# A change to a kernel

A Trainium2 kernel in Tile. Each change is traced through the code before it is run; then its result is given, and at the end why.

## The inputs

From the reference program:

~~~python
D_MODEL = 2048
BATCH = 1
SEQ = 512
DEPTH = 1
HEAD_DIM = 64
A_HEADS = 8
A_WIDTH = A_HEADS * HEAD_DIM
DILATED_PAIRS = ((128, 1), (512, 4), (2048, 16))
B_WIDTH = 512
CONV_WIDTH = 31
C_Q_HEADS = 16
C_KV_HEADS = 2
C_WIDTH = C_Q_HEADS * HEAD_DIM
C_WINDOW = 128
MIX_WIDTH = A_WIDTH + B_WIDTH + C_WIDTH
IN_WIDTHS = (A_WIDTH, A_WIDTH, A_WIDTH,
             B_WIDTH, B_WIDTH,
             C_WIDTH, C_KV_HEADS * HEAD_DIM, C_KV_HEADS * HEAD_DIM)
IN_WIDTH = sum(IN_WIDTHS)
D_FF = -(-(8 * D_MODEL) // (3 * 256)) * 256
BLOCK = 128
EPS = 1e-6
kernel_name = "hybrid_dilated_conformer_swa_sink_block"
_drawn_inputs = setup_inputs
def setup_inputs(seed: int = 0) -> dict:
    key = jax.random.key(seed)
    ks = jax.random.split(key, 17)
    f32 = jnp.float32
    nrm = lambda k, shp: jax.random.normal(k, shp, dtype=f32)
    return {
        "x": nrm(ks[0], (BATCH, SEQ, D_MODEL)),
        "norm1_g": 1.0 + 0.02 * nrm(ks[1], (DEPTH, D_MODEL)),
        "w_in": nrm(ks[2], (DEPTH, D_MODEL, IN_WIDTH)) * D_MODEL ** -0.5,
        "a_q_g": 1.0 + 0.02 * nrm(ks[3], (DEPTH, HEAD_DIM)),
        "a_k_g": 1.0 + 0.02 * nrm(ks[4], (DEPTH, HEAD_DIM)),
        "conv_w": nrm(ks[5], (DEPTH, CONV_WIDTH, B_WIDTH)) * CONV_WIDTH ** -0.5,
        "conv_b": 0.02 * nrm(ks[6], (DEPTH, B_WIDTH)),
        "conv_ln_g": 1.0 + 0.02 * nrm(ks[7], (DEPTH, B_WIDTH)),
        "conv_ln_b": 0.02 * nrm(ks[8], (DEPTH, B_WIDTH)),
        "c_q_g": 1.0 + 0.02 * nrm(ks[9], (DEPTH, HEAD_DIM)),
        "c_k_g": 1.0 + 0.02 * nrm(ks[10], (DEPTH, HEAD_DIM)),
        "c_sinks": 0.5 * nrm(ks[11], (DEPTH, C_Q_HEADS)),
        "w_out": nrm(ks[12], (DEPTH, MIX_WIDTH, D_MODEL)) * MIX_WIDTH ** -0.5,
        "norm2_g": 1.0 + 0.02 * nrm(ks[13], (DEPTH, D_MODEL)),
        "w_gate": nrm(ks[14], (DEPTH, D_MODEL, D_FF)) * D_MODEL ** -0.5,
        "w_up": nrm(ks[15], (DEPTH, D_MODEL, D_FF)) * D_MODEL ** -0.5,
        "w_down": nrm(ks[16], (DEPTH, D_FF, D_MODEL)) * D_FF ** -0.5,
    }
def setup_inputs(seed=0):
    import zlib
    import numpy as np
    out = dict(_drawn_inputs(seed))
    spreads = {}
    factors = {'norm1_g': 6.191,
     'a_q_g': 8.0,
     'a_k_g': 8.0,
     'conv_b': 17.287,
     'conv_ln_g': 35.366,
     'conv_ln_b': 36.42,
     'c_q_g': 8.0,
     'c_k_g': 8.0,
     'c_sinks': 200.0,
     'norm2_g': 12.438}
    for name, (base, spread) in spreads.items():
        noise = np.random.default_rng([zlib.crc32(name.encode()), seed]).standard_normal(out[name].shape)
        drawn = base * np.exp(spread * noise) if base else spread * noise
        out[name] = __import__('jax').numpy.asarray(drawn.astype(out[name].dtype))
    for name, factor in factors.items():
        out[name] = (out[name] * factor).astype(out[name].dtype)
    return out
~~~

## The kernel

This version passes the check below. Parts that the changes do not touch are left out, as marked.

~~~python
from collections import defaultdict
from contextlib import ExitStack
import concourse.bass as bass
import concourse.tile as tile
from concourse import mybir
from concourse._compat import with_exitstack
from concourse.masks import make_identity
F32 = mybir.dt.float32
F32R = mybir.dt.float32r
I32 = mybir.dt.int32
AF = mybir.ActivationFunctionType
ALU = mybir.AluOpType
P = 128
T = 512
NT = T // P
D = 2048
KT = D // P
HD = 64
HALF = (slice(0, HD), slice(HD, 2 * HD))
EPS = 1e-6
BIG = -1.0e30
NF = 44
F_CHUNKS = [44]
N_IN = 30
HEAD4 = 4
TAPS = 31
NB = 4
OUT_ORDER = (list(range(16)), [n + o for n in range(6) for o in (0, 8)] + [6, 7, 14, 15])
TAP_TICKS = 1.72
SQ, VD, TD, EV = 3, 4, 2, 1
C_TICKS = (1, 6, 2, 2, 2, 2, 5, 1, 3)
A_TICKS = (0, 8, 2, 1, 3, 1, 3, 1, 2)
PROJ = ("bu0 bg0 bu1 bg1 cv ck cq0 bu2 cq3 cq1 cq5 bu3 cq2 bg2 cq7 "
        "bg3 ak2 cq4 ak0 av0 cq6 aq0 ak1 av1 aq1 av2 aq2 ak3 av3 aq3").split()
ROWS = "c0 c1 c2 c4 c5 c3 c7 c6 a0 a1 b2 b1 b0 b3 a2 a3".split()
N_SLOTS = 75
RAW_PLAIN = "22b sb 21 22a 11 sa 12".split()
RAW_BUFS = 7
RAW_EARLY = 5
SPLIT_BUFS = 3
X_AHEAD = 8
SPLIT_AHEAD = 2
ORDER = (5, 1, 7, 6, 2, 4, 3)
TH = T // 2
NJ = KT // 2
NP = NF // 2
GU_ORDER = [*range(1, 5), *range(6, NP), 0, 5]
STAY = (0, 5)
_A = [0, 0, 0, 0, 1, 2, 3, 4]
_B = [n + 5 for n in range(8)]
_C = [n + 13 for n in range(8)]
DOWN = [(n, *w) for ab in (zip(_A, _B), zip(_B, _C)) for n, w in enumerate(ab)]
DOWN += [(0, 13, 18), *((n, 13 + n, NP + _A[n]) for n in (3, 2, 1, 4, 5, 6, 7)), (0, 18, NP)]
FROM = [min(w[1] for w in DOWN[t:]) for t in range(len(DOWN))]
UP_TO = [max(end, 21 if n == 0 and 13 <= first else 0) for n, first, end in DOWN]
UP_TO = [max(UP_TO[:t + 1]) for t in range(len(DOWN))]
LAST = {n: t for t, (n, _, _) in enumerate(DOWN)}
FIRST = {n: t for t, (n, _, _) in reversed([*enumerate(DOWN)])}
LAID = (5, 7, 6, 4, 3, 1, 2)
C_G1, C_G2, C_CW, C_CB, C_LG, C_LB, C_QK, C_SINK, C_ALL = 0, 16, 32, 156, 160, 164, 168, 172, 188
class Ticks:
    def __init__(self):
        self.now = 0
        self.due = defaultdict(list)
    def after(self, n, fn, *args):
        self.due[self.now + n].append((fn, args))
    def tick(self):
        for fn, args in self.due.pop(self.now, []):
            fn(*args)
        self.now += 1
    def drain(self):
        while self.due:
            self.tick()
class Heads(dict):
    def __init__(self, shared):
        super().__init__()
        self.shared = shared
    def __missing__(self, key):
        return self.shared[key]
@with_exitstack
def kernel_body(ctx: ExitStack, tc: tile.TileContext, xT, wi, wo, wgu, wd, cst_in, outT):
    nc = tc.nc
    cp = ctx.enter_context(tc.tile_pool(name="consts", bufs=1))
    wp = ctx.enter_context(tc.tile_pool(name="weights", bufs=1))
    sp = ctx.enter_context(tc.tile_pool(name="slots", bufs=N_SLOTS))
    ctx.enter_context(tc.manual_schedule())
    psum = {}
    def open_banks(**pools):
        if psum:
            psum.pop("stack").close()
        psum["stack"] = ctx.enter_context(ExitStack())
        for name, bufs in pools.items():
            psum[name] = psum["stack"].enter_context(
                tc.tile_pool(name=f"{name}{len(pools)}", bufs=bufs, space=bass.MemoryType.PSUM))
    open_banks(banks=8)
    ticks = Ticks()
    def slot(name, dt=F32, cols=T):
        return sp.tile([P, cols], dt, name=name, tag="s")
    def bank(name, cols=T):
        return psum["banks"].tile([P, cols], F32, name=name, tag="b")
    units = [wi[0][:, :T], wi[0][:, T:]] + [wi[u] for u in range(1, 2 * N_IN)]
    units += [wo[2 * n + half] for half in range(2) for n in OUT_ORDER[half]]
    entries, works = [], []
    sums = defaultdict(list)
    first_sum = []
    raws, held = {}, {}
    def take(buf, key, n=1024):
        assert buf not in held
        held[buf] = key
        raws[key] = (wp.tile([P, 1024], F32, name=f"w{key}", tag=f"raw{buf}", bufs=1), n)
        return raws[key][0]
    def drop(key):
        for buf in [b for b, k in held.items() if k == key]:
            held.pop(buf)
        return raws.pop(key)
    for u, unit in enumerate(units):
        entries.append((RAW_PLAIN[u % RAW_BUFS], u, [unit]))
        works.append((u, True, nc.vector))
    def group(name, m, n, blocks):
        key = {k: (k, name) for k in ("11", "12", "21", "22", "s")}
        for k in ("21", "22", "11", "12"):
            entries.append((k + "ab"[m] if k == "22" else k, key[k], blocks[k]))
        u = len(works)
        def add(to, a, b, last=None):
            def go():
                if to == a:
                    out = raws[key[to]][0]
                else:
                    out = take("s" + "ab"[m], key[to], n)
                nc.gpsimd.tensor_add(out[:, :n], raws[key[a]][0][:, :n], raws[key[b]][0][:, :n])
                if last:
                    drop(key[last])
            return go
        sums[u - 4].append(add("s", "21", "22"))
        sums[u - 3].append(add("21", "21", "11"))
# ... lines 136 to 139 left out
    for p in GU_ORDER:
        for m in range(2):
            group(f"{'gu'[m]}{p}", m, 1024, {f"{i + 1}{k + 1}": [wgu[4 * (p + i * NP) + 2 * m + k]]
                                             for i in range(2) for k in range(2)})
    def down_block(n, half, first, end):
        parts = [(first, min(end, NP)), (0, end - NP)] if first < NP else [(first - NP, end - NP)]
        return [bass.AP(tensor=wd.tensor, offset=wd.offset + (n * P * NF + half * NP + a) * P,
                        ap=[[NF * P, P], [1, (b - a) * P]]) for a, b in parts if b > a]
    for t, (n, first, end) in enumerate(DOWN):
        group(f"d{t}", t % 2, (end - first) * P, {f"{i + 1}{k + 1}": down_block(n + 8 * i, k, first, end)
                                                  for i in range(2) for k in range(2)})
    splits, nears = {}, {}
    at = {"entry": 0, "split": 0, "use": 0}
    def pump(limit):
        while at["entry"] < len(entries) and len(raws) < limit and entries[at["entry"]][0] not in held:
            buf, key, parts = entries[at["entry"]]
            t, o = take(buf, key, sum(p.shape[-1] for p in parts)), 0
            for part in parts:
                nc.sync.dma_start(t[:, o:o + part.shape[-1]], part)
                o += part.shape[-1]
            at["entry"] += 1
    def near_of(u, t, n):
        if u not in nears:
            nears[u] = psum["high"].tile([P, 1024], F32R, name=f"wn{u}", tag="h")
            nc.scalar.copy(nears[u][:, :n], t[:, :n])
    def split_up_to(i):
        while at["split"] <= min(i, len(works) - 1):
# ... lines 167 to 169 left out
            hi = wp.tile([P, 1024], F32R, name=f"wh{u}", tag="hi", bufs=SPLIT_BUFS)
            lo = wp.tile([P, 1024], F32R, name=f"wl{u}", tag="lo", bufs=SPLIT_BUFS)
            if eng or "high" not in psum:
                eng = eng or nc.vector
                nc.scalar.copy(hi[:, :n], t[:, :n])
                eng.tensor_sub(lo[:, :n], t[:, :n], hi[:, :n].bitcast(F32))
            else:
                near_of(u, t, n)
                near = nears.pop(u)
                nc.scalar.copy(hi[:, :n], t[:, :n])
                nc.vector.tensor_sub(lo[:, :n], t[:, :n], near[:, :n].bitcast(F32))
            splits[u] = (hi, lo)
            at["split"] += 1
    def sums_now():
        for fn in sums.pop(at["use"], ()):
            fn()
    def next_unit(ahead=SPLIT_AHEAD):
        sums_now()
        u = at["use"]
        at["use"] += 1
        split_up_to(u + ahead)
        pump(RAW_EARLY if u < 20 else RAW_BUFS)
        return splits.pop(u)
    def mm3(out, wh, wl, xh, xl, start, stop):
        nc.tensor.matmul(out, wh, xh, start=start, stop=False)
        nc.tensor.matmul(out, wh, xl, start=False, stop=False)
        nc.tensor.matmul(out, wl, xh, start=False, stop=stop)
    cst = cp.tile([P, C_ALL], F32, name="cst")
    nc.scalar.dma_start(cst, cst_in)
    xs = []
    def load_first(k):
        x = slot(f"x{k}")
        nc.sync.dma_start(x, xT[k])
        xs.append(x)
# ... lines 204 to 208 left out
    nhalf = cp.tile([P, 8], F32, name="nhalf")
    nc.vector.memset(nhalf, -0.5)
    early = cp.tile([P, 1], F32, name="early")
    nc.scalar.activation(early, nhalf[:, :1], AF.Square)
    ident = cp.tile([P, P], F32, name="ident")
    make_identity(nc, ident)
    ones = cp.tile([P, 1], F32, name="ones")
    nc.vector.memset(ones, 1.0)
    bones = cp.tile([P, 2], F32, name="bones")
# ... lines 218 to 220 left out
    def col(i):
        return cst[:, i:i + 1]
    def stat_rows(out, src, rhs):
        for i in range(NT):
            nc.tensor.matmul(out[:, i], src[:, i * P:(i + 1) * P], rhs, start=True, stop=True)
    def spread(src4, name, b=None):
        b = bank(name) if b is None else b
        for i in range(NT):
            nc.tensor.transpose(b[:, i * P:(i + 1) * P], src4[:, i:i + 1].to_broadcast([P, P]), ident)
        return b
    def small(name, cols=NT):
        return cp.tile([P, cols], F32, name=name, tag="small", bufs=24)
# ... lines 233 to 235 left out
    gqk = cp.tile([P, 2], F32, name="gqk")
    nsink = cp.tile([P, 16], F32, name="nsink")
    di = slot("di", I32)
    nc.gpsimd.iota(di, pattern=[[-1, T]], base=3 * P, channel_multiplier=1)
    di2 = slot("di2", I32)
    nc.gpsimd.iota(di2[:, :2 * P], pattern=[[-1, 2 * P]], base=P, channel_multiplier=1)
    def masks():
        df, m4, r = slot("df"), slot("m4", I32), slot("r")
        nc.vector.tensor_copy(df, di)
        nc.vector.tensor_single_scalar(m4, di, 3, op=ALU.bitwise_and)
        nc.vector.tensor_scalar(r, m4, 0.0, None, op0=ALU.is_equal)
        nc.vector.scalar_tensor_tensor(mult_a, df, 128.0, r, op0=ALU.is_le, op1=ALU.add)
        nc.vector.tensor_single_scalar(m4, di, 15, op=ALU.bitwise_and)
        nc.vector.tensor_scalar(r, m4, 0.0, None, op0=ALU.is_equal)
        nc.vector.tensor_add(mult_a, mult_a, r)
        nc.vector.scalar_tensor_tensor(mult_a, df, 0.0, mult_a, op0=ALU.is_ge, op1=ALU.mult)
        nc.vector.tensor_scalar(bias_a, mult_a, 0.0, BIG, op0=ALU.is_equal, op1=ALU.mult)
        nc.vector.tensor_copy(df[:, :2 * P], di2[:, :2 * P])
        nc.vector.tensor_scalar(r[:, :2 * P], df[:, :2 * P], 127.0, None, op0=ALU.is_le)
        nc.vector.scalar_tensor_tensor(r[:, :2 * P], df[:, :2 * P], 0.0, r[:, :2 * P], op0=ALU.is_ge, op1=ALU.mult)
        nc.vector.tensor_scalar(bias_c, r[:, :2 * P], 0.0, BIG, op0=ALU.is_equal, op1=ALU.mult)
        for i in range(2):
            nc.vector.scalar_tensor_tensor(gqk[:, i:i + 1], col(C_QK + 2 * i), 8.0, col(C_QK + 2 * i + 1),
                                           op0=ALU.mult, op1=ALU.mult)
        nc.vector.tensor_scalar(nsink, cst[:, C_SINK:C_SINK + 16], -1.0, None, op0=ALU.mult)
    h_hi, h_lo = [], []
    ssum = slot("ssum")
    def scaled(x, g, tag, k):
        hi, lo = slot(f"{tag}h{k}", F32R), slot(f"{tag}l{k}", F32R)
        nc.scalar.activation(hi, x, AF.Copy, scale=g)
        nc.vector.scalar_tensor_tensor(lo, x, g, hi.bitcast(F32), op0=ALU.mult, op1=ALU.subtract)
        return hi, lo
    def add_square(acc, x, k, tag, eng=nc.gpsimd):
        if k == 0:
            nc.scalar.activation(acc, x, AF.Square)
        else:
            sq = slot(f"{tag}{k}")
            nc.scalar.activation(sq, x, AF.Square)
            eng.tensor_add(acc, acc, sq)
    def token_scale(acc, n, name, b=None):
        b = bank(name, NT) if b is None else b
        stat_rows(b[:, :, None], acc, ones)
        v, r = small(name + "v"), small(name + "r")
        nc.vector.tensor_scalar(v, b, 1.0 / n, EPS, op0=ALU.mult, op1=ALU.add)
        nc.gpsimd.tensor_tensor(r, v, nhalf[:, :NT], op=ALU.pow)
        return v, r
    g4 = [bank(f"in{j}") for j in range(HEAD4)]
    h_hl = {}
    for k in range(2):
        h_hl[k] = scaled(xs[k], col(C_G1 + k), "h", k)
        split_up_to(k)
    pump(RAW_EARLY)
    add_square(ssum, xs[0], 0, "sq")
    for k in range(KT):
        if k < 2 or k % 2 == 0:
            wh, wl = next_unit()
            o = 0
        if k + X_AHEAD < KT:
            load_first(k + X_AHEAD)
        if k + 2 < KT:
            h_hl[k + 2] = scaled(xs[k + 2], col(C_G1 + k + 2), "h", k + 2)
        if k + 1 < KT:
            add_square(ssum, xs[k + 1], k + 1, "sq")
        hi, lo = h_hl.pop(k)
        h_hi.append(hi)
        h_lo.append(lo)
        for j in range(HEAD4):
            mm3(g4[j], wh[:, o:o + P], wl[:, o:o + P], hi, lo, k == 0, k == KT - 1)
            o += P
    xs = None
    c64 = cp.tile([P, NT], F32, name="c64")
    r1b = slot("r1b")
    v1, r1 = token_scale(ssum, D, "n1")
    nc.vector.tensor_scalar(c64, v1, HD * EPS, None, op0=ALU.mult)
    masks()
    def project(name):
        b = bank(name)
        for half in range(2):
            wh, wl = next_unit()
            for kk in range(8):
                k = 8 * half + kk
                s = slice(kk * P, (kk + 1) * P)
                mm3(b, wh[:, s], wl[:, s], h_hi[k], h_lo[k], k == 0, k == KT - 1)
                if kk % 2 == 1:
                    ticks.tick()
        return b
    def spread_r1():
        b = spread(r1, "r1s")
        nc.scalar.copy(r1b, b)
    hconv, yconv = {}, {}
    def glu(j, bu, bg):
        t = slot(f"bg{j}")
        nc.vector.tensor_mul(t, bg, r1b)
        nc.scalar.activation(t, t, AF.Sigmoid)
        u = slot(f"bu{j}")
        nc.vector.tensor_mul(u, bu, r1b)
        nc.gpsimd.tensor_mul(u, u, t)
        hconv[j] = u
    def tap(j, i):
        w = TAPS - 1 - i
        c = col(C_CW + j * TAPS + w)
        if i == 0:
            yconv[j] = slot(f"y{j}")
            nc.vector.tensor_scalar(yconv[j], hconv[j], c, col(C_CB + j), op0=ALU.mult, op1=ALU.add)
        else:
            nc.vector.scalar_tensor_tensor(yconv[j][:, i:], hconv[j][:, :T - i], c, yconv[j][:, i:],
                                           op0=ALU.mult, op1=ALU.add)
        if i == TAPS - 1:
            hconv.pop(j)
    ln = {}
    def ln_sum():
        s = slot("lns")
        nc.vector.tensor_add(s, yconv[0], yconv[1])
        nc.vector.tensor_add(s, s, yconv[2])
        nc.vector.tensor_add(s, s, yconv[3])
        ln["s"] = s
    def ln_mean():
        b = bank("lnm", NT)
        stat_rows(b[:, :, None], ln.pop("s"), ones)
        ln["mu"] = small("mu")
        nc.vector.tensor_scalar(ln["mu"], b, 1.0 / 512, None, op0=ALU.mult)
    def ln_center():
        b = spread(ln["mu"], "mus")
        for j in range(NB):
            nc.vector.tensor_sub(yconv[j], yconv[j], b)
    def ln_square():
        ln["s"] = slot("lnv")
        for j in range(NB):
            add_square(ln["s"], yconv[j], j, "lq", nc.vector)
    def ln_var():
        ln["r"] = token_scale(ln.pop("s"), 512, "lv")[1]
    def ln_out(mix):
        b = spread(ln["r"], "lrs")
        for j in range(NB):
            nc.vector.tensor_mul(yconv[j], yconv[j], b)
        for j in range(NB):
            nc.scalar.activation(yconv[j], yconv[j], AF.Silu, bias=col(C_LB + j), scale=col(C_LG + j))
            mix[f"b{j}"] = yconv[j]
    def head_scales(b, name, then):
        raw = slot(name + "raw")
        nc.scalar.copy(raw, b)
        def flip():
            b2 = bank(name + "f")
            for i in range(NT):
                nc.tensor.transpose(b2[:, i * P:(i + 1) * P], raw[:, i * P:(i + 1) * P], ident)
            ticks.after(1, square, b2)
        def square(b2):
            sq = slot(name + "sq")
            nc.scalar.activation(sq, b2, AF.Square)
            ticks.after(1, total, sq)
        def total(sq):
            v = cp.tile([P, NT, 2], F32, name=name + "v", tag="hsv", bufs=3)
            nc.vector.tensor_reduce(v.rearrange("p a b -> p (a b)"), sq.rearrange("p (a b) -> p a b", b=HD),
                                    axis=mybir.AxisListType.X, op=ALU.add)
            nc.vector.tensor_add(v, v, c64[:, :, None].to_broadcast([P, NT, 2]))
            ticks.after(1, power, v)
        def power(v):
            r = cp.tile([P, NT, 2], F32, name=name + "r", tag="hsr", bufs=4)
            nc.gpsimd.tensor_tensor(r, v, nhalf.rearrange("p (a b) -> p a b", b=2), op=ALU.pow)
            then(r)
        ticks.after(SQ, flip)
        return raw
    def do_q(box, b, name):
        def then(r):
            box["rq"] = r
        raw = head_scales(b, name, then)
        box["q at"] = ticks.now + SQ + 4
        q = box["q"] = [slot(f"{name}{h}", F32R) for h in range(2)]
        def high():
            hi = slot(f"{name}hi", F32R)
            nc.scalar.copy(hi, raw)
            ticks.after(1, low, hi)
        def low(hi):
            lo = slot(f"{name}lo", F32R)
            nc.vector.tensor_sub(lo, raw, hi.bitcast(F32))
            for h in range(2):
                nc.sync.dma_start(q[h][HALF[h]].bitcast(F32), hi[HALF[h]].bitcast(F32))
                nc.sync.dma_start(q[h][HALF[1 - h]].bitcast(F32), lo[HALF[h]].bitcast(F32))
        ticks.after(1, high)
    def do_k(box, b, name, gi):
        def then(r):
            ticks.after(2, widen, r)
# ... lines 418 to 420 left out
        def widen(r):
            wide = slot(name + "wide")
            nc.scalar.copy(wide.rearrange("p (a b c) -> p a b c", a=NT, b=2),
                           r[:, :, :, None].to_broadcast([P, NT, 2, HD]))
            ticks.after(1, flip, wide)
        def flip(wide):
            b2 = bank(name + "t")
            for i in range(NT):
                nc.tensor.transpose(b2[:, i * P:(i + 1) * P], wide[:, i * P:(i + 1) * P], ident)
            ticks.after(1, scale, b2)
        def scale(b2):
            for h in range(2):
                both.append(slot(f"{name}{h}"))
                nc.vector.scalar_tensor_tensor(both[h][HALF[h]], raw[HALF[h]], gqk[HALF[h], gi:gi + 1], b2[HALF[h]],
                                               op0=ALU.mult, op1=ALU.mult)
            ticks.after(1, twin)
        def twin():
            for h in range(2):
                nc.sync.dma_start(both[h][HALF[1 - h]], both[h][HALF[h]])
            ticks.after(TD, high)
        def high():
            box["k"] = [(slot(f"{name}h{h}", F32R), slot(f"{name}l{h}", F32R)) for h in range(2)]
            for h in range(2):
                nc.scalar.copy(box["k"][h][0], both[h])
            ticks.after(1, low)
        def low():
            for h, (hi, lo) in enumerate(box["k"]):
                nc.vector.tensor_sub(lo, both[h], hi.bitcast(F32))
    def do_v(box, b, name):
        vs = slot(name + "s")
        nc.vector.tensor_mul(vs, b, r1b)
        def flip():
            b2 = bank(name + "t")
            for i in range(NT):
                nc.tensor.transpose(b2[:, i * P:(i + 1) * P], vs[:, i * P:(i + 1) * P], ident)
            ticks.after(1, high, b2.rearrange("p (a b c) -> p a b c", a=NT, b=2))
        def high(src):
            box["v"] = [slot(f"{name}{h}", F32R).rearrange("p (a b c) -> p a b c", a=NT, b=2) for h in range(2)]
            for h in range(2):
                nc.scalar.copy(box["v"][h][:, :, h], src[:, :, h])
            ticks.after(1, low, src)
        def low(src):
            for h, v in enumerate(box["v"]):
                nc.vector.tensor_sub(v[:, :, 1 - h], src[:, :, h], v[:, :, h].bitcast(F32))
        box["v at"] = ticks.now + VD + 3
        ticks.after(VD, flip)
    UNITS = {
# ... lines 468 to 470 left out
    TBANKS = {
# ... lines 472 to 475 left out
    def attention(kind, box, mix, mi, heads):
# ... lines 477 to 482 left out
        def head(h):
            es = {}
            d = cp.tile([P, 4, NT], F32, name=f"{name}d{h}", tag="soft", bufs=6)
            mx, nm, den, rd = (d[:, i] for i in range(4))
            banks = {}
            def scores(u):
                q = box["q"][h]
                kh, kl = box["k"][h]
                b = banks[u] = bank(f"{name}s{h}{u}")
                for i, k0, n, o in us[u]:
                    qs, ks = slice(i * P, (i + 1) * P), slice(k0, k0 + n)
                    nc.tensor.matmul(b[:, o:o + n], q[:, qs], kh[:, ks], start=True, stop=False)
                    nc.tensor.matmul(b[:, o:o + n], q[:, qs], kl[:, ks], start=False, stop=True)
            def top(u):
                b, rq = banks[u], box["rq"]
                s = slice(us[u][0][0], us[u][-1][0] + 1)
                for i, k0, n, o in reversed(us[u]):
                    nc.vector.tensor_tensor_reduce(b[:, o:o + n], b[:, o:o + n], mask[:, mw - n:],
                                                   op0=ALU.add, op1=ALU.max, scale=1.0, scalar=-3.0e38,
                                                   accum_out=mx[:, i:i + 1])
                nc.vector.scalar_tensor_tensor(nm[:, s], mx[:, s], -1.0, rq[:, s, h], op0=ALU.mult, op1=ALU.mult)
                if kind == "c":
                    nc.vector.tensor_scalar(nm[:, s], nm[:, s], nsink[:, heads[h]:heads[h] + 1], None, op0=ALU.min)
            def exps(u):
                b, rq = banks.pop(u), box["rq"]
                e = es[u] = slot(f"{name}e{h}{u}")
                s = slice(us[u][0][0], us[u][-1][0] + 1)
                for i, k0, n, o in us[u]:
                    acc = dict(accum_out=den[:, i:i + 1]) if kind == "c" else {}
                    nc.scalar.activation(e[:, o:o + n], b[:, o:o + n], AF.Exp, bias=nm[:, i:i + 1],
                                         scale=rq[:, i, h:h + 1], **acc)
                if kind == "c":
                    nc.scalar.activation(mx[:, s], nm[:, s], AF.Exp, bias=col(C_SINK + heads[h]))
            def norm(u):
                e = es[u]
                s = slice(us[u][0][0], us[u][-1][0] + 1)
                if kind == "c":
                    nc.vector.tensor_add(den[:, s], den[:, s], mx[:, s])
                else:
                    for i, k0, n, o in us[u]:
                        nc.vector.scalar_tensor_tensor(e[:, o:o + n], e[:, o:o + n], 1.0, mult_a[:, T - n:],
                                                       op0=ALU.mult, op1=ALU.mult, accum_out=den[:, i:i + 1])
                nc.vector.reciprocal(rd[:, s], den[:, s])
                for i, k0, n, o in us[u]:
                    nc.gpsimd.tensor_scalar(e[:, o:o + n], e[:, o:o + n], rd[:, i:i + 1], None, op0=ALU.mult)
            ph, pl = {}, {}
            def block(i, j):
                for u, un in enumerate(us):
                    for ii, k0, n, o in un:
                        if ii == i:
                            f = o + j * P - k0
                            return es[u][:, f:f + P]
            def flip(t):
                b = bank(f"{name}t{h}{t}")
                o = 0
                for j, i0, i1 in TBANKS[kind][t]:
                    for i in range(i0, i1 + 1):
                        nc.tensor.transpose(b[:, o:o + P], block(i, j), ident)
                        o += P
                ticks.after(ev, high, t, b, o)
            def high(t, b, o):
                ph[t] = slot(f"{name}ph{h}{t}", F32R)
                nc.scalar.copy(ph[t][:, :o], b[:, :o])
                ticks.after(EV, low, t, b, o)
            def low(t, b, o):
                pl[t] = slot(f"{name}pl{h}{t}", F32R)
                nc.vector.tensor_sub(pl[t][:, :o], b[:, :o], ph[t][:, :o].bitcast(F32))
            def weigh():
                b = bank(f"{name}o{h}")
                vals = box["v"][h]
                first = True
                for t, tb in enumerate(TBANKS[kind]):
                    o = 0
                    for j, i0, i1 in tb:
# ... lines 557 to 565 left out
            def out_high(b):
                if h == 0:
                    st["mix"] = slot(f"mix_{mi}")
                nc.scalar.copy(st["mix"][HALF[h]], b[HALF[1 - h]])
                ticks.after(EV, out_rows, b)
            def out_rows(b):
                m = st["mix"]
                nc.vector.tensor_add(m[HALF[h]], m[HALF[h]], b[HALF[h]])
                if h == 1:
                    mix[mi] = m
                    if late:
                        ticks.after(1, split_mix, mi)
            at_v = (len(us) - 1) * step + s1 + sx + s2 + fl + len(TBANKS[kind]) - 1 + ev + EV + we
            t0 = max(ticks.now + ready, head_at[0], box["q at"] - s1, box["k at"], box["v at"] - at_v)
            head_at[0] = t0 + every
            t0 -= ticks.now
            for u in range(len(us)):
                tu = t0 + u * step
                ticks.after(tu, scores, u)
                ticks.after(tu + s1, top, u)
                ticks.after(tu + s1 + sx, exps, u)
                ticks.after(tu + s1 + sx + s2, norm, u)
            for t in range(len(TBANKS[kind])):
                ticks.after(t0 + (len(us) - 1) * step + s1 + sx + s2 + fl + t, flip, t)
            ticks.after(t0 + at_v, weigh)
        head(0)
        head(1)
    mix, late = {}, []
    m_hi, m_lo = {}, {}
    def split_mix(name):
        if name not in m_hi:
            m = mix.pop(name)
            hi, lo = slot(f"mh_{name}", F32R), slot(f"ml_{name}", F32R)
            nc.scalar.copy(hi, m)
            nc.vector.tensor_sub(lo, m, hi.bitcast(F32))
            m_hi[name], m_lo[name] = hi, lo
    ticks.after(1, spread_r1)
    ticks.after(2, glu, 0, g4[0], g4[1])
    ticks.after(2, glu, 1, g4[2], g4[3])
    g4 = None
    taps = [(j, i) for j in range(NB) for i in range(TAPS)]
    for n, (j, i) in enumerate(taps):
        ticks.after(3 + int(n * TAP_TICKS), tap, j, i)
    t_ln = 4 + int(len(taps) * TAP_TICKS)
    ticks.after(t_ln, ln_sum)
    ticks.after(t_ln + 2, ln_mean)
    ticks.after(t_ln + 4, ln_center)
    ticks.after(t_ln + 6, ln_square)
    ticks.after(t_ln + 9, ln_var)
    ticks.after(t_ln + 12, ln_out, mix)
    shared = {}
    boxes = {"c": shared}
    part = {}
    for name in PROJ[HEAD4:]:
        kind, what, j = name[0], name[1], name[2:]
        if name == PROJ[-1]:
            for n, row in enumerate(ROWS[:2]):
                ticks.after(4 + n, split_mix, row)
        b = project(name)
        if kind == "b":
            part[what + j] = b
            if what == "g":
                ticks.after(0, glu, int(j), part.pop("u" + j), part.pop("g" + j))
            continue
        if kind == "c":
            box = Heads(shared) if j else shared
        else:
            box = boxes.setdefault(j, {})
        if what == "k":
            do_k(box, b, name, 1 if kind == "c" else 0)
        elif what == "v":
            do_v(box, b, name)
        else:
            do_q(box, b, name)
        if what == "q":
            if kind == "a":
                boxes.pop(j)
            attention(kind, box, mix, kind + j, (int(j), int(j) + 8) if kind == "c" else None)
    b = box = boxes = shared = None
    x2 = {}
    ssum2 = slot("ssum2")
    xr = {}
    def load_x(i):
        if i < KT:
            n = OUT_ORDER[0][i]
            xr[n] = slot(f"xr{n}")
            nc.sync.dma_start(xr[n], xT[n])
    ops = {}
    x2d = {n: tc.dram_tile([P, T], F32, name=f"x2d{n}") for n in range(KT)}
    def halves(t):
        return t[:, :TH], t[:, TH:]
    def operand(q, j, src):
        t = ops[q, j] = slot(f"h{q}_{j}", F32R)
        hi, lo = halves(t)
        nc.scalar.copy(hi, src)
        nc.vector.tensor_sub(lo, src, hi.bitcast(F32))
    h2, tops = {}, {}
    def residual(n, b, half):
        if half == 0:
            t = x2[n] = xr.pop(n)
            nc.vector.tensor_add(t, t, b)
            return
        t = x2[n]
        nc.vector.tensor_add(t, t, b)
        nc.sync.dma_start(x2d[n], t)
        if n < KT - 1:
            ticks.after(0, scale_x2, n)
        else:
            scale_x2(n)
    def scale_x2(n):
        t = x2.pop(n)
        h2[n], sq = slot(f"h2_{n}"), slot(f"sr{n}")
        nc.scalar.activation(h2[n], t, AF.Copy, scale=col(C_G2 + n))
        nc.scalar.activation(sq if n else ssum2, t, AF.Square)
        if n < KT - 1:
            ticks.after(1, add_x2, n, sq)
        else:
            add_x2(n, sq)
    def add_x2(n, sq):
        j = n % NJ
        eng = nc.gpsimd if n < KT - 2 else nc.vector
        if n < NJ:
            tops[j] = slot(f"ta{j}")
            (h11, h12), n1 = halves(h2[j]), tops[j][:, :TH]
            eng.tensor_sub(n1, h11, h12)
            ticks.after(1, operands, j, (1, h11), (5, n1))
        else:
            (h11, h12), (h21, h22) = halves(h2.pop(j)), halves(h2.pop(n))
            ta, tb = tops.pop(j), slot(f"tb{j}")
            n3, (n2, n4) = ta[:, TH:], halves(tb)
            eng.tensor_sub(n3, h12, h22)
            eng.tensor_sub(n2, n3, h11)
            eng.tensor_add(n4, n2, h21)
            soon = n < KT - 1
            ticks.after(soon, operands, j, (7, n3), (6, n2), (2, h21))
            ticks.after(1 + soon, operands, j, (4, n4), (3, h22))
        if n == NJ - 1:
            ticks.after(4, nc.vector.tensor_add, ssum2, ssum2, sq)
        elif n:
            ticks.after(1 if eng is nc.gpsimd else 2, eng.tensor_add, ssum2, ssum2, sq)
    def operands(j, *made):
        for q, src in made:
            operand(q, j, src)
    def split_rows(k):
        for name in ROWS[k:k + 3]:
            if name in mix:
                split_mix(name)
    def first_two(*ns):
        two = [(bank(f"o0_{n}"), *next_unit(SPLIT_AHEAD - i)) for i, n in enumerate(ns)]
        for k in range(8):
            row = ROWS[k]
            while row not in m_hi and row not in mix:
                ticks.tick()
            split_rows(k)
            s = slice(k * P, (k + 1) * P)
            for b, wh, wl in two:
                mm3(b, wh[:, s], wl[:, s], m_hi[row], m_lo[row], k == 0, k == 7)
            ticks.tick()
        for i, n in enumerate(ns):
            residual(n, two[i][0], 0)
            load_x(i + 2)
    load_x(0)
    load_x(1)
    late.append(True)
    for half in range(2):
        for i, n in enumerate(OUT_ORDER[half]):
            if half == 0 and i < 2:
                if i == 0:
                    first_two(*OUT_ORDER[0][:2])
                continue
            if half == 1 and i == 2:
                ticks.drain()
                b = None
                open_banks(banks=4, high=2)
            b = bank(f"o{half}_{n}")
            wh, wl = next_unit()
            if half == 1 and i == KT - 1:
                first_sum.pop()()
            for kk in range(8):
                k = 8 * half + kk
                row = ROWS[k]
                while row not in m_hi and row not in mix:
                    ticks.tick()
                split_rows(k)
                s = slice(kk * P, (kk + 1) * P)
                mm3(b, wh[:, s], wl[:, s], m_hi[row], m_lo[row], kk == 0, kk == 7)
                if kk % 4 == 3 or i == 0 or (half == 1 and n == KT - 1 and kk % 2):
                    ticks.tick()
            if half == 1 and i == KT - 1:
                for u in range(at["split"], at["split"] + 2):
                    near_of(u, *raws[works[u][0]])
            residual(n, b, half)
            if half == 0:
                load_x(i + 2)
                if i >= 8 and ROWS[i] in mix:
                    split_mix(ROWS[i])
        for row in ROWS[8 * half:8 * half + 8]:
            if half == 0:
                m_hi.pop(row), m_lo.pop(row)
    m_hi = m_lo = r1b = mult_a = bias_a = bias_c = None
    r2b = cp.tile([P, 3 * TH], F32, name="r2b")
    R_12, R_21, R_1, R_2 = r2b[:, :T], r2b[:, TH:], r2b[:, :TH], r2b[:, TH:T]
    n2 = {}
    outs = [bank(f"out{i}") for i in range(4)]
    def norm2a():
        n2["b"] = psum["high"].tile([P, 1024], F32, name="n2s", tag="h")
        n2["r"] = token_scale(ssum2, D, "n2", n2["b"][:, :NT])[1]
    def norm2b():
        b = spread(n2["r"], "r2s", n2.pop("b")[:, T:])
        nc.scalar.copy(R_12, b)
        nc.scalar.copy(r2b[:, T:], b[:, :TH])
    acts = {}
    od = {p: tc.dram_tile([P, 7 * T], F32, name=f"od{p}") for p in range(NP)}
    evacs, extras = [], []
    flip = [1]
    def run(queue):
        for fn, *args in queue.pop(0) if queue else ():
            fn(*args)
    def later(n, fn, *args, queue=evacs):
        while len(queue) <= n:
            queue.append([])
        queue[n].append((fn, *args))
    class Block:
        def __init__(self, name, m):
            self.name = name
            self.banks = dict(zip((5, 1, 7, 6), outs if m == 0 else (outs[3], outs[1], outs[2], outs[0])))
            self.banks.update({3: self.banks[5], 4: self.banks[7], 2: self.banks[1]})
        def multiply(self, q, w, xs, first=0, last=True):
            wh, wl = w
            b = self.banks[q]
            at = [(x, slice(j * P, (j + 1) * P)) for j, x in enumerate(xs, first)]
            begin = first == 0 and q in (5, 1, 6, 7)
            for low in ((0, 1) if flip[0] else (1, 0)):
# ... lines 799 to 806 left out
        def both(self, q, out):
            nc.vector.tensor_reduce(out, self.banks[q].rearrange("p (a b) -> p b a", a=2),
                                    axis=mybir.AxisListType.X, op=ALU.add)
        def add(self, q, out, first=None, sign=nc.vector.tensor_add):
            main, rest = halves(self.banks[q])
            sign(out, out if first is None else first, main)
            sign(out, out, rest)
    class Wide(Block):
        def __init__(self, p, m, gate):
            super().__init__(f"{'gu'[m]}{p}", m)
            self.p, self.gate = p, gate
        def done(self, q):
# ... lines 819 to 826 left out
            elif q == 6:
                self.add(6, self.u2, self.u1)
                nc.gpsimd.tensor_sub(self.r[:, :TH], self.r[:, :TH], self.u2)
            elif q == 2:
                self.both(2, self.r[:, TH:])
                self.finish(self.r, self.gate and self.gate.r)
            elif q == 4:
                c21 = self.l[:, TH:]
                main, rest = halves(self.banks[4])
                nc.vector.tensor_sub(c21, main, self.u2)
                nc.vector.tensor_add(c21, c21, rest)
# ... lines 838 to 845 left out
        def finish(self, t, gate):
            nc.gpsimd.tensor_mul(t, t, gate if gate is not None else R_21)
            if gate is None:
                later(0, nc.scalar.activation, t, t, AF.Silu, queue=extras)
                later(1, nc.gpsimd.tensor_mul, t, t, R_21, queue=extras)
        def sums1(self):
            self.gate = None
            self.ta, self.tb = slot(f"{self.name}ta"), slot(f"{self.name}tb")
            (c12, c21), (c22, c11), (n1, n3) = halves(self.l), halves(self.r), halves(self.ta)
            nc.gpsimd.tensor_sub(n1, c11, c12)
            nc.gpsimd.tensor_sub(n3, c12, c22)
        def sums2(self):
            (c12, c21), (c22, c11) = halves(self.l), halves(self.r)
            (n1, n3), (n2, n4) = halves(self.ta), halves(self.tb)
            nc.gpsimd.tensor_sub(n2, n3, c11)
            nc.gpsimd.tensor_add(n4, n2, c21)
        def piece(self, at, src):
            n = src.shape[-1] // TH
            near = psum["high"].tile([P, 1024], F32R, name=f"{self.name}n{at}", tag="h")[:, :n * TH]
# ... lines 865 to 875 left out
        def piece1(self):
            self.piece(0, self.ta)
        def piece2(self):
            self.piece(2, self.tb)
            self.ta = self.tb = None
        def piece3(self):
            self.piece(4, self.r)
        def piece4(self):
            self.piece(6, self.l[:, TH:])
            self.l = self.r = None
    y = {}
    yd = {n: tc.dram_tile([P, T], F32, name=f"yd{n}") for n in range(KT)}
    def load_y(t):
        if t < len(DOWN):
            k = DOWN[t][0]
            for n in (k, k + 8):
                if t > FIRST[k]:
                    y[t, n] = slot(f"y{t}_{n}")
                    nc.sync.dma_start(y[t, n], yd[n])
                if t == LAST[k]:
                    x2[n] = slot(f"x2_{n}")
                    nc.sync.dma_start(x2[n], x2d[n])
    class Down(Block):
        def __init__(self, t):
            super().__init__(f"d{t}", t % 2)
            self.n = DOWN[t][0]
            self.out = outT if t == LAST[self.n] else yd
            self.tail = t == len(DOWN) - 1
            self.first = t == FIRST[self.n]
            pair = (self.n, self.n + 8)
            self.y1, self.y2 = [slot(f"y{t}_{n}") if self.first else y.pop((t, n)) for n in pair]
            if t == LAST[self.n]:
                for n, into in zip(pair, (self.y1, self.y2)):
                    later(1, nc.gpsimd.tensor_add, into, into, x2.pop(n), queue=extras)
        def store(self, n, t, cols):
            def go():
                nc.sync.dma_start(self.out[n][:, cols], t[:, cols])
            if self.tail:
                go()
            else:
                later(0, go, queue=extras)
        def done(self, q):
            one, two = slice(0, TH), slice(TH, T)
            if q == 1:
                self.u = slot(f"{self.name}u")
                self.u1, self.u2 = halves(self.u)
                self.both(1, self.u1)
            elif q == 7:
                if self.first:
                    self.both(7, self.y2[:, two])
                else:
                    self.add(7, self.y2[:, two])
                self.add(5, self.y2[:, two], sign=nc.vector.tensor_sub)
            elif q == 6:
                self.add(6, self.u2, self.u1)
                nc.gpsimd.tensor_sub(self.y2[:, two], self.y2[:, two], self.u2)
                if not self.first:
                    nc.gpsimd.tensor_sub(self.y2[:, one], self.y2[:, one], self.u2)
                    nc.gpsimd.tensor_add(self.y1[:, two], self.y1[:, two], self.u2)
                    self.u = self.u1 = self.u2 = None
                self.store(self.n + 8, self.y2, two)
            elif q != 5:
                t, n, cols = {2: (self.y1, self.n, one), 4: (self.y2, self.n + 8, one), 3: (self.y1, self.n, two)}[q]
                out = t[:, cols]
                if not self.first:
# ... lines 941 to 946 left out
                else:
                    main, rest = halves(self.banks[q])
                    nc.vector.tensor_sub(out, main, self.u2)
                    nc.vector.tensor_add(out, out, rest)
                self.store(n, t, cols)
    def load_act(q, pairs):
        for j in pairs:
            if j in STAY or (q, j) in acts:
                continue
            acts[q, j] = slot(f"a{q}_{j}", F32R)
            at = LAID.index(q)
            nc.sync.dma_start(acts[q, j].bitcast(F32), od[j % NP][:, at * T:(at + 1) * T])
    blk = gate = None
    for g in range(2 * NP + len(DOWN)):
# ... lines 961 to 965 left out
        else:
            n, first, end = DOWN[t]
            blk = Down(t)
        for i, q in enumerate(ORDER):
            sums_now()
            run(evacs)
            w = next_unit()
            if g == 0 and ticks.due:
                for first in (0, NJ // 2):
# ... lines 975 to 984 left out
            if t == -1:
                for j in range(NJ):
                    ops.pop((q, j))
                if i < len(ORDER) - 2:
                    later(1 if i < len(ORDER) - 3 else 3, load_act, ORDER[i + 2], range(*DOWN[0][1:]), queue=extras)
            elif 0 <= t < len(DOWN) - 1:
                for j in range(FROM[t], FROM[t + 1]):
                    acts.pop((q, j))
                later(1, load_act, q, range(UP_TO[t], UP_TO[t + 1]), queue=extras)
            if t >= -1 and i == 3:
# ... lines 995 to 1000 left out
def _layout(i):
# ... lines 1002 to 1006 left out
    at = {"a": {"q": 0, "k": 512, "v": 1024}, "b": {"u": 1536, "g": 2048}, "c": {"k": 3584, "v": 3712}}
    tiles = []
    for name in PROJ:
        kind, what, j = name[0], name[1], int(name[2:] or 0)
        if kind + what == "cq":
            o = 2560 + HD * j
            tiles.append([*range(o, o + HD), *range(o + 8 * HD, o + 9 * HD)])
        else:
            o = at[kind][what] + P * j
            tiles.append(range(o, o + P))
    cols = np.concatenate([np.asarray(list(t)) for t in tiles])
    w = w[:, :, cols].reshape(KT, P, N_IN, P)
    head = w[:, :, :HEAD4].reshape(8, 2, P, HEAD4, P).transpose(0, 2, 1, 3, 4).reshape(8, P, 1024)
    rest = w[:, :, HEAD4:].reshape(2, 8, P, N_IN - HEAD4, P).transpose(3, 0, 2, 1, 4).reshape(-1, P, 1024)
    wi = np.concatenate([head, rest])
    rows = []
    for name in ROWS:
        kind, j = name[0], int(name[1:])
        if kind == "c":
            o = 1024 + HD * j
# ... lines 1027 to 1032 left out
    gu = [f[n][0].reshape(2, 8, P, NF, P).transpose(3, 0, 2, 1, 4) for n in ("w_gate", "w_up")]
    wgu = np.ascontiguousarray(np.stack(gu, axis=1)).reshape(4 * NF, P, 1024)
    wd, at = [], 0
    for n in F_CHUNKS:
        part = f["w_down"][0][at * P:(at + n) * P].reshape(n, P, KT, P)
        wd.append(part.transpose(2, 1, 0, 3).reshape(-1))
        at += n
    wd = np.concatenate(wd).reshape(NF * P, D)
    def per_channel(v, n):
        return v.reshape(n, P).T
    def per_dim(v):
        return np.tile(v, 2)[:, None]
# ... lines 1045 to 1051 left out
    assert cst.shape == (P, C_ALL)
    return {"xT": xT, "wi": wi, "wo": wo, "wgu": wgu, "wd": wd, "cst": np.ascontiguousarray(cst)}
def kernel(**inputs):
    import numpy as np
# ... lines 1056 to 1059 left out
    args = [nc.dram_tensor(n, a.shape, mybir.dt.from_np(a.dtype), kind="ExternalInput").ap()
            for n, a in arrays.items()]
    out = nc.dram_tensor("out_T", (KT, P, T), F32, kind="ExternalOutput").ap()
    with tile.TileContext(nc) as tc:
        kernel_body(tc, *args, out)
    r = run_bass_kernel_spmd(nc, [arrays], core_ids=[0])
    got = r.results[0]["out_T"].reshape(D, T)
    return np.ascontiguousarray(got.T).reshape(1, T, D)
~~~

## The check

Each version is built for the chip and then run in the instruction-level simulator with its race detector on. The run must end, and the outputs must be finite and agree with the reference within bounds. A version can fail by a data race, a semaphore race, a deadlock, NaN or inf, wrong values, a read of memory that it has not written, or a refusal by the build. The simulator fills memory that was never written with NaN and refuses most reads of bytes that still belong to an earlier tile. Tile gives a tile its slot at its first write; tiles of one tag take their slots in the order in which the code first writes them, while other ready work may be reordered; a deadlock over slots is found when the kernel is built.

## Change 1, to the kernel above

~~~diff
--- before.py
+++ after.py
@@ -34,6 +34,7 @@
         "bg3 ak2 cq4 ak0 av0 cq6 aq0 ak1 av1 aq1 av2 aq2 ak3 av3 aq3").split()
 ROWS = "c0 c1 c2 c4 c5 c3 c7 c6 a0 a1 b2 b1 b0 b3 a2 a3".split()
 N_SLOTS = 75
+COLUMN_BANKS = 3
 RAW_PLAIN = "22b sb 21 22a 11 sa 12".split()
 RAW_BUFS = 7
 RAW_EARLY = 5
@@ -86,18 +87,21 @@
     ctx.enter_context(tc.manual_schedule())
     psum = {}
     def open_banks(**pools):
-        if psum:
+        if "stack" in psum:
             psum.pop("stack").close()
         psum["stack"] = ctx.enter_context(ExitStack())
         for name, bufs in pools.items():
             psum[name] = psum["stack"].enter_context(
                 tc.tile_pool(name=f"{name}{len(pools)}", bufs=bufs, space=bass.MemoryType.PSUM))
-    open_banks(banks=8)
+    psum["tiles"] = ctx.enter_context(tc.tile_pool(name="tiles", bufs=COLUMN_BANKS, space=bass.MemoryType.PSUM))
+    open_banks(banks=8 - COLUMN_BANKS)
     ticks = Ticks()
     def slot(name, dt=F32, cols=T):
         return sp.tile([P, cols], dt, name=name, tag="s")
     def bank(name, cols=T):
         return psum["banks"].tile([P, cols], F32, name=name, tag="b")
+    def column(name):
+        return psum["tiles"].tile([P, T], F32, name=name, tag="c")
     units = [wi[0][:, :T], wi[0][:, T:]] + [wi[u] for u in range(1, 2 * N_IN)]
     units += [wo[2 * n + half] for half in range(2) for n in OUT_ORDER[half]]
     entries, works = [], []
@@ -279,7 +283,7 @@
         nc.vector.tensor_scalar(v, b, 1.0 / n, EPS, op0=ALU.mult, op1=ALU.add)
         nc.gpsimd.tensor_tensor(r, v, nhalf[:, :NT], op=ALU.pow)
         return v, r
-    g4 = [bank(f"in{j}") for j in range(HEAD4)]
+    g4 = [(column if j < COLUMN_BANKS else bank)(f"in{j}") for j in range(HEAD4)]
     h_hl = {}
     for k in range(2):
         h_hl[k] = scaled(xs[k], col(C_G1 + k), "h", k)
@@ -309,7 +313,7 @@
     nc.vector.tensor_scalar(c64, v1, HD * EPS, None, op0=ALU.mult)
     masks()
     def project(name):
-        b = bank(name)
+        b = column(name)
         for half in range(2):
             wh, wl = next_unit()
             for kk in range(8):
@@ -698,7 +702,7 @@
             eng.tensor_add(n4, n2, h21)
             soon = n < KT - 1
             ticks.after(soon, operands, j, (7, n3), (6, n2), (2, h21))
-            ticks.after(1 + soon, operands, j, (4, n4), (3, h22))
+            ticks.after(2, operands, j, (4, n4), (3, h22))
         if n == NJ - 1:
             ticks.after(4, nc.vector.tensor_add, ssum2, ssum2, sq)
         elif n:
@@ -711,7 +715,7 @@
             if name in mix:
                 split_mix(name)
     def first_two(*ns):
-        two = [(bank(f"o0_{n}"), *next_unit(SPLIT_AHEAD - i)) for i, n in enumerate(ns)]
+        two = [(column(f"o0_{n}"), *next_unit(SPLIT_AHEAD - i)) for i, n in enumerate(ns)]
         for k in range(8):
             row = ROWS[k]
             while row not in m_hi and row not in mix:
@@ -736,8 +740,8 @@
             if half == 1 and i == 2:
                 ticks.drain()
                 b = None
-                open_banks(banks=4, high=2)
-            b = bank(f"o{half}_{n}")
+                open_banks(banks=4 - COLUMN_BANKS, high=2)
+            b = column(f"o{half}_{n}")
             wh, wl = next_unit()
             if half == 1 and i == KT - 1:
                 first_sum.pop()()
@@ -766,7 +770,7 @@
     r2b = cp.tile([P, 3 * TH], F32, name="r2b")
     R_12, R_21, R_1, R_2 = r2b[:, :T], r2b[:, TH:], r2b[:, :TH], r2b[:, TH:T]
     n2 = {}
-    outs = [bank(f"out{i}") for i in range(4)]
+    outs = [(column if i < COLUMN_BANKS else bank)(f"out{i}") for i in range(4)]
     def norm2a():
         n2["b"] = psum["high"].tile([P, 1024], F32, name="n2s", tag="h")
         n2["r"] = token_scale(ssum2, D, "n2", n2["b"][:, :NT])[1]
~~~

### Trace

1. The diff, hunk by hunk.
- `COLUMN_BANKS = 3`: a new constant.
- `open_banks` tests `"stack" in psum`. A pool `tiles` of 3 PSUM buffers is entered before it, the first `banks` pool has 5 instead of 8, and `column()` makes a [128, 512] fp32 tile, tag `c`.
- `g4`: in0, in1, in2 become columns, in3 a bank.
- `project`: its accumulator becomes a column.
- `add_x2`: the operands for products 4 and 3 come at tick 2 instead of `1 + soon`.
- `first_two` and the output loop: accumulators become columns.
- The second `open_banks` takes `banks=4 - COLUMN_BANKS`, which is 1, and high=2.
- `outs`: three columns and one bank.

2. Space. A [128, 512] fp32 tile is 2048 bytes per partition, one bank. Phase one: 3 + 5 = 8 banks, 16 KiB. Phase two: 3 + 1 plus two `high` tiles of 1024 fp32, which are 4096 bytes or two banks each, so 3 + 1 + 4 = 8. The Trainium skill's PSUM page gives 8 banks of 2 KiB, so both phases fit exactly.

3. Does the new test in `open_banks` close the right pool? On the first call `psum` holds only `tiles`, so `"stack" in psum` is false and nothing is popped; the old `if psum:` would have raised a KeyError. On the second call the stack is popped and closed, while `tiles` lies outside it and stays open. `"high" not in psum` in `split_up_to` is unaffected, since no pool named high exists earlier. This closes.

4. Are the operands legal? A column has the same shape, dtype and space as a bank. Matmuls write it with the same start and stop flags; VectorE and ScalarE read it. `begin = first == 0 and q in (5, 1, 6, 7)` does not depend on which pool owns a bank. No GpSimd or DMA operand becomes PSUM in the diff.

5. First trip of `project`. Live columns on entry: in0, in1, in2, all written by the `mm3(g4[j], ...)` loop. Their readers are queued by `ticks.after(2, glu, 0, g4[0], g4[1])` and `ticks.after(2, glu, 1, g4[2], g4[3])`. `g4 = None` reads nothing. So all three slots of tag `c` are occupied, and each is freed only once `glu` has read it.

6. The next projection is PROJ[4], cv. `b = column(name)` makes a fourth tile of tag `c`, first written by `mm3(b, ...)` at half 0, kk 0. Question: is any of the three readers emitted before that write? `ticks.now` is 0 there. The first `ticks.tick()` follows kk = 1 and runs due[0]; the second follows kk = 3 and runs due[1], which is `spread_r1`; the third follows kk = 5 and runs due[2], the two `glu` calls. So the cv matmuls for kk 0 to 5, 18 instructions, stand in the code ahead of both `glu` calls.

7. Could `glu` still execute first, VectorE being another engine? It begins with `nc.vector.tensor_mul(t, bg, r1b)`. `r1b` is written by `nc.scalar.copy(r1b, b)` in `spread_r1`, whose source bank comes from `nc.tensor.transpose(...)`. Those four transposes are TensorE instructions emitted after kk = 3 of cv, behind 12 matmuls of cv. The Trainium skill's TensorE page says only LDWEIGHTS is pulled ahead, and matmuls, which a transpose is, keep program order.

8. The cycle on TensorE in program order: the first cv matmul needs a `c` slot; the slot needs `glu`; `glu` needs `r1b`; `r1b` needs the transposes; the transposes stand behind the first cv matmul. The old code had 8 banks for in0 to in3, n1, cv and r1s, seven in all, so cv took a free one. Now the free banks lie in the other pool and cannot serve tag `c`.

9. Could the builder move the transposes before cv? Their tile r1s is in tag `b`, with 5 slots of which in3 and at most n1 are taken, so they have a slot and depend only on `r1`. A scheduler that reorders ready work could emit them first and break the cycle. But the body enters `tc.manual_schedule()`, and the `Ticks` machinery places the deferred instructions by hand, which points to the written order being kept. That is the one thing on which the cycle depends.

10. The column wait later in the projections. The order is bu2 cq3 cq1 cq5 bu3 cq2 bg2 cq7 bg3. bu2 stays until `glu` after bg2, bu3 until after bg3. While cq2 runs, bu2 and bu3 hold two slots. `do_q` emits `nc.scalar.copy(raw, b)` right after the projection, so cq2's slot can serve bg2. It is tight, with no cycle by accessors.

11. The `banks` pool of 5 must now carry score, flip and weigh tiles of overlapping heads. In `attention` the depths and TBANKS lines are left out, so whether 5 suffices in written order cannot be counted; it adds to the same risk.

12. Output phase. `first_two` takes two columns and their readers come in `residual` before the third. Each later `o` tile is read by `residual` straight after its matmuls, so three slots rotate. `outs` needs three columns whose previous tiles have been read by `residual`, and one bank of the new single-slot pool. This closes.

13. `ticks.after(2, operands, j, (4, n4), (3, h22))`: for n < KT - 1, `1 + soon` was already 2. Only n = 15 moves, from 1 tick to 2. The consumption at g == 0 has left-out lines, but the block drives ticks while `ticks.due` holds, and products 4 and 3 are last in ORDER. Nothing printed shows a read of `ops[4, 7]` so early.

14. Weighing. The pools fit, the operands are legal, and no value changes. The one heavy finding is steps 5 to 8: a fourth column is demanded while three are held by readers that depend on TensorE work written after the demand. In the written order this is a cycle over slots, met before the first projection finishes and found at build. Only reordering by the builder would avoid it. The forecast is a deadlock.

Verdict before the run: it deadlocks (chance of passing: 23 in 100).

### Result

The version deadlocked.

~~~text
DeadlockException: Deadlock detected!
Tile cv_544 (needed by I-551, InstMatmult from kernel.py::198) is waiting for a slot of tag 'c' of pool 'tiles' (bufs=3); all of that tag's slots are held by in0_125, in1_126, in2_127.
Tile w19_667 (needed by I-668, InstDMACopy from kernel.py::162) is waiting for a slot of tag 'rawsa' of pool 'weights' (bufs=1); all of that tag's slots are held by w12_352.
If the tiles on a line above must be live at the same time, raise bufs= for their tag or give some of them another tag.
  line 1067, in kernel: with tile.TileContext(nc) as tc:
~~~

## Trying a fix

Steps 5 to 8 found it: `cv_544`, needed by I-551 at line 198 inside `mm3`, wants a slot of tag 'c', pool 'tiles', bufs=3, while in0_125, in1_126 and in2_127 hold all three. The `g4` line set it off. `w19_667` is the stalled weight stream behind it. The sweep also meets cq7 asking for a column while bu2, bu3 and bg2 await the deferred `glu`.

~~~diff
--- before.py
+++ after.py
@@ -284,5 +284,5 @@
         nc.gpsimd.tensor_tensor(r, v, nhalf[:, :NT], op=ALU.pow)
         return v, r
-    g4 = [(column if j < COLUMN_BANKS else bank)(f"in{j}") for j in range(HEAD4)]
+    g4 = [(column if j < COLUMN_BANKS - 1 else bank)(f"in{j}") for j in range(HEAD4)]
     h_hl = {}
     for k in range(2):
@@ -630,5 +630,5 @@
             part[what + j] = b
             if what == "g":
-                ticks.after(0, glu, int(j), part.pop("u" + j), part.pop("g" + j))
+                glu(int(j), part.pop("u" + j), part.pop("g" + j))
             continue
         if kind == "c":
~~~

With in0 and in1 in columns, cv has the third; in2, in3, n1 and r1s take four of the five banks, so `spread_r1` can run and free both pairs. Calling `glu` at once puts the readers of bu2 and bg2 ahead of cq7. The main risk is the pool of five banks: scores, flips and weigh tiles of overlapping heads could together exceed it, where eight were shared before. Moving two slot requests one tick earlier is a smaller risk. Chance of passing: 56 in 100.

The patched version passed the check.

The run confirms that the patched version builds and passes; it was not run on a chip. Giving `in2` a bank cures the start and gives up that tile's column. The direct `glu` call was not tested alone, so neither its need nor the cycle at cq7 is proven. The forecast's "two slot requests" is wrong: `glu` runs for j = 2 and 3 and asks for two slots each time, four in all. Five banks sufficed.

## Why change 1 failed

The deciding rule, stated under The check, is that a tile gets its slot at its first write; the slot stays held until its tile's last access. Where the written order is kept, a reader frees it in time only if nothing that the reader depends on stands behind the waiting write on the same engine. The written order, which `manual_schedule()` suggests is kept, is borne out by the result. Before the change one shared tag of eight banks protected these lines, since a seventh tile still found a free one.

On a chip. The build stops while the instructions are being ordered, so no program exists and nothing reaches a chip.

The trace in hindsight. Steps 5 to 8 decided it, and their counts hold on recount: 6 × 3 = 18 matmuls before `glu`, 4 × 3 = 12 before the transposes, seven old banks.

Step 9 left open whether the builder would lift the transposes over cv; the result settles that it did not. Step 11 could not count the `banks` pool because lines are left out; the patched version keeps five and passed, so five suffice there.

Step 10 stops one trip early. As cq7 starts in the failing version, bu2, bu3 and bg2 hold all three columns, since `ticks.after(0, glu, ...)` runs only at cq7's first tick, after the matmuls for kk 0 and 1. Whether that would block was not run, because the patched version moves the call. Step 13 rests partly on left-out lines.

To carry over. When tiles move from a shared tag to a smaller tag of their own, count the live holders at each first write, and check whether the reader that frees a slot, or anything that it depends on, stands behind that write on the same engine.
